# A change to a kernel

A Trainium2 kernel in Tile. Each change is traced through the code before it is run; then its result is given, and at the end why.

## The inputs

From the reference program:

~~~python
D_MODEL = 1024
BATCH = 1
SEQ = 2048
DEPTH = 1
N_MIXERS = 2
N_HEADS = 16
HEAD_DIM = D_MODEL // N_HEADS
KV_LATENT = D_MODEL // 4
IDX_HEADS = 8
IDX_DIM = 64
TOPK_MAX = 256
Q_BLOCK = 128
POOL_WINDOWS = (2, 4, 8, 16)
POOL_GROUPS = len(POOL_WINDOWS)
POOL_GROUP_DIM = D_MODEL // POOL_GROUPS
D_FF = -(-(8 * D_MODEL) // (3 * 256)) * 256
Q_COLS = N_HEADS * HEAD_DIM
QIDX_COLS = IDX_HEADS * IDX_DIM
A_IN_DIM = Q_COLS + KV_LATENT + QIDX_COLS + IDX_DIM + IDX_HEADS
N_A_LAYERS = (DEPTH + N_MIXERS - 1) // N_MIXERS
N_B_LAYERS = DEPTH // N_MIXERS
DEEPNORM_ALPHA = (2 * DEPTH) ** 0.25
DEEPNORM_BETA = (8 * DEPTH) ** -0.25
LN_EPS = 1e-5
RMS_EPS = 1e-6
kernel_name = 'hybrid_dsa_pool_deepnorm'
_drawn_inputs = setup_inputs
def setup_inputs(seed: int = 0) -> dict:
    key = jax.random.key(seed)
    ks = jax.random.split(key, 17)
    nrm = jax.random.normal
    f32 = jnp.float32
    d = D_MODEL
    return {
        'x': nrm(ks[0], (BATCH, SEQ, d), f32),
        'a_w_in': nrm(ks[1], (N_A_LAYERS, d, A_IN_DIM), f32) * d ** -0.5,
        'a_w_uk': nrm(ks[2], (N_A_LAYERS, N_HEADS, KV_LATENT, HEAD_DIM), f32) * KV_LATENT ** -0.5,
        'a_w_uv': nrm(ks[3], (N_A_LAYERS, N_HEADS, KV_LATENT, HEAD_DIM), f32) * KV_LATENT ** -0.5,
        'a_kv_norm_g': 1.0 + 0.02 * nrm(ks[4], (N_A_LAYERS, KV_LATENT), f32),
        'a_w_o': nrm(ks[5], (N_A_LAYERS, Q_COLS, d), f32) * (Q_COLS ** -0.5) * DEEPNORM_BETA,
        'b_w_in': nrm(ks[6], (N_B_LAYERS, d, d), f32) * d ** -0.5,
        'b_w_grp': nrm(ks[7], (N_B_LAYERS, POOL_GROUPS, POOL_GROUP_DIM, POOL_GROUP_DIM), f32) * POOL_GROUP_DIM ** -0.5,
        'b_scale': 1.0 + 0.1 * nrm(ks[8], (N_B_LAYERS, d), f32),
        'b_w_o': nrm(ks[9], (N_B_LAYERS, d, d), f32) * (d ** -0.5) * DEEPNORM_BETA,
        'f_w_gu': nrm(ks[10], (DEPTH, d, 2 * D_FF), f32) * d ** -0.5,
        'f_w_down': nrm(ks[11], (DEPTH, D_FF, d), f32) * (D_FF ** -0.5) * DEEPNORM_BETA,
        'ln_mix_g': 1.0 + 0.02 * nrm(ks[12], (DEPTH, d), f32),
        'ln_mix_b': 0.02 * nrm(ks[13], (DEPTH, d), f32),
        'ln_ffn_g': 1.0 + 0.02 * nrm(ks[14], (DEPTH, d), f32),
        'ln_ffn_b': 0.02 * nrm(ks[15], (DEPTH, d), f32),
    }
def setup_inputs(seed=0):
    import zlib
    import numpy as np
    out = dict(_drawn_inputs(seed))
    spreads = {}
    factors = {'a_kv_norm_g': 8.0,
     'ln_mix_g': 2.771,
     'ln_ffn_g': 8.252,
     'ln_ffn_b': 8.229,
     'ln_mix_b': 6.164}
    for name, (base, spread) in spreads.items():
        noise = np.random.default_rng([zlib.crc32(name.encode()), seed]).standard_normal(out[name].shape)
        drawn = base * np.exp(spread * noise) if base else spread * noise
        out[name] = jnp.asarray(drawn.astype(out[name].dtype))
    for name, factor in factors.items():
        out[name] = (out[name] * factor).astype(out[name].dtype)
    return out
~~~

## The kernel

This version passes the check below. Parts that the changes do not touch are left out, as marked.

~~~python
import itertools
import math
from contextlib import ExitStack
import numpy as np
import concourse.bass as bass
import concourse.tile as tile
from concourse import mybir
from concourse.masks import make_identity
F32 = mybir.dt.float32
F32R = mybir.dt.float32r
F16 = mybir.dt.float16
BF16 = mybir.dt.bfloat16
I32 = mybir.dt.int32
U16 = mybir.dt.uint16
I16 = mybir.dt.int16
I8 = mybir.dt.int8
AF = mybir.ActivationFunctionType
ALU = mybir.AluOpType
AX = mybir.AxisListType
PSUM = bass.MemoryType.PSUM
DRAM = bass.MemoryType.DRAM
P = 128
D = 1024
T = 2048
KT = D // P
H = 16
HD = 64
NPAIR = H // 2
C = 256
IH = 8
TOPK = 256
DFF = 2816
NFF = DFF // P
NB = T // P
QUART = 512
NQUART = T // QUART
BPQ = QUART // P
ALPHA = 2.0 ** 0.25
NEG = -1.0e30
OFF_Q, OFF_C, OFF_QI, OFF_KI, OFF_WI = 0, 1024, 1280, 1792, 1856
WCOLS = 1056
XB = 8
NSM, NAQ, NPT = 14, 2, 4
EARLY = 0, 5, 8
NEV, NRL, NRAW = 3, 2, 2
NHI, NLO = 2, 2
NCS = 4
ORDER = "i0 w0 k0 h0 i1 k1 i2 k2 i3 k3 h3 h2 h1 f0".split()
BITS = {0: ([2], [3]), 1: ([4, 5], [6, 7]), 2: ([8, 9], [10, 11]), 3: ([12, 13], [14, 15])}
def chunks(n):
    assert n <= 1024 and n != 640
    return [(0, n)] if n <= 512 else [(0, 512), (512, n - 512)]
def wide(n):
    if n == 640:
        c = 384
    elif n <= 1024:
        return [(0, n)]
    else:
        c = {1152: 768, 1280: 768, 1408: 896, 1536: 768, 1664: 768, 1792: 896}.get(n, 1024)
    return [(0, c), (c, n - c)]
def trunk(tc, x, w_in, w_uk, w_uv, kv_g, w_o, w_gu, w_down, lm_g, lm_b, lf_g, lf_b, out, stop=99):
# ... lines 62 to 64 left out
    cst = es.enter_context(tc.tile_pool(name="cst", bufs=1))
    dram = es.enter_context(tc.tile_pool(name="dram", bufs=1, space=DRAM))
    class Banks:
        def __init__(self, name, **tags):
            self.tags = tags
            self.name = name
        def __enter__(self):
            self.cm = tc.tile_pool(name=self.name, bufs=1, space=PSUM, reuse_waits="tile")
            self.pool = self.cm.__enter__()
            return self
        def __exit__(self, *a):
            return self.cm.__exit__(*a)
        def __call__(self, tag):
            n, w = self.tags[tag]
            return self.pool.tile([P, 512 * w], F32, name=tag, tag=tag, bufs=n)
    ident = cst.tile([P, P], F32, name="ident")
    make_identity(nc, ident)
    phalf = cst.tile([P, BPQ], F32, name="phalf")
    nc.vector.memset(phalf, -0.5)
    one = cst.tile([P, 1], F32, name="one")
    nc.vector.memset(one, 1.0)
    top2 = cst.tile([P, 1], F32, name="top2")
    nc.gpsimd.memset(top2, 2.0 ** -17 - 2.0)
    it8 = cst.tile([P, 8], F32, name="it8")
    for i in range(8):
        nc.gpsimd.memset(it8[:, i:i + 1], float(i + 1))
    lima = cst.tile([P, NB], F32, name="lima")
    for b in range(NB):
        nc.gpsimd.memset(lima[:, b:b + 1], float(2 * TOPK - 1 - (b + 1) * P))
    sums = {3: cst.tile([P, 4, H], F32, name="sums3")}
    qis = dram.tile([2, IH * HD, T], F32, name="qis")
    qs = dram.tile([NPAIR, 2, P, T], F32, name="qs")
    ks = dram.tile([NPAIR, 2, P, T], F32, name="ks")
    vs = dram.tile([T, D], F32, name="vs")
    os_ = dram.tile([NPAIR, P, T], F32, name="os_")
    rsd = dram.tile([NB, H, P], F32, name="rsd")
    hs = dram.tile([T, D], F32, name="hs")
    ht = [dram.tile([KT, P, QUART], F32, name=f"ht{q}") for q in range(NQUART)]
    gs = [dram.tile([NFF // 2, P, T // 2], F32, name=f"gs{i}") for i in range(7)]
    wkv = dram.tile([4, 2, P, D], F32, name="wkv")
    xs = dram.tile([NQUART, KT, 2, P, QUART], F32, name="xs")
    class Two:
        def __init__(self, first, second):
            self.first, self.second = first, second
        def tile(self, shape, dt, **k):
            return (self.first if k.get("tag") in ("wh", "wl", "wr", "hx01", "hx11", "s2", "s3") else self.second).tile(shape, dt, **k)
    def f(ap):
        return ap.bitcast(F32)
    def col(t, i):
        return t[:, i:i + 1]
    def split_lo(lo, src, hi, eng=None):
        (eng or nc.vector).tensor_tensor(out=lo, in0=src, in1=f(hi), op=ALU.subtract)
    def rsqrt_small(pool, var, eps, scale, tag, w=1, eng=nc.vector):
        v, y, t, z = (pool.tile([P, w], F32, name=tag + c, tag=tag + c, bufs=3) for c in "vytz")
        eng.tensor_scalar(out=v, in0=var, scalar1=scale, scalar2=eps, op0=ALU.mult, op1=ALU.add)
        nc.gpsimd.tensor_tensor(out=y, in0=v, in1=phalf[:, :w], op=ALU.pow)
        if w == 1:
            nc.vector.scalar_tensor_tensor(t, y, v, y, op0=ALU.mult, op1=ALU.mult)
        else:
            eng.tensor_tensor(out=t, in0=y, in1=y, op=ALU.mult)
            eng.tensor_tensor(out=t, in0=t, in1=v, op=ALU.mult)
        eng.tensor_scalar(out=t, in0=t, scalar1=-0.5, scalar2=1.5, op0=ALU.mult, op1=ALU.add)
        eng.tensor_tensor(out=z, in0=t, in1=y, op=ALU.mult)
        return z
    def wview(t, dims):
        n = int(np.prod(dims))
        pat = {2: "p (a b) -> p a b", 3: "p (a b c) -> p a b c"}[len(dims)]
        return t[:, :n].rearrange(pat, **dict(zip("abc", dims)))
    def load_split(pool, tag, dims, loads, nraw=NRAW, nhi=NHI, nlo=NLO, cols=WCOLS):
        raw = pool.tile([P, cols], F32, name=tag + "raw", tag=tag + "raw", bufs=nraw)
        hi = pool.tile([P, cols], F32R, name=tag + "hi", tag=tag + "hi", bufs=nhi)
        lo = pool.tile([P, cols], F32R, name=tag + "lo", tag=tag + "lo", bufs=nlo)
        n = int(np.prod(dims))
        for fn, src in loads:
            nc.sync.dma_start(out=fn(wview(raw, dims)), in_=src)
        nc.gpsimd.tensor_scalar(out=hi[:, :n], in0=raw[:, :n], scalar1=1.0, scalar2=1.0, op0=ALU.mult, op1=ALU.mult)
        split_lo(lo[:, :n], raw[:, :n], hi[:, :n], nc.gpsimd)
        return wview(hi, dims), wview(lo, dims)
    def transposed(pool, bk, tag, src, t0, bufs, natbufs=2, nat=None, spill=None):
        his, los = [], []
        for kt in range(KT):
            if nat is not None:
                if kt % 4 == 0:
                    for a in range(BPQ):
                        nc.sync.dma_start(out=nat[a][:, kt * P:(kt + 4) * P], in_=src[t0 + a * P:t0 + (a + 1) * P, kt * P:(kt + 4) * P])
                xn = [nat[a][:, kt * P:(kt + 1) * P] for a in range(BPQ)]
            else:
                xt = pool.tile([P, BPQ, P], F32, name=tag + "n", tag=tag + "n", bufs=natbufs)
# ... lines 153 to 157 left out
            hi = pool.tile([P, QUART], F32R, name=tag + "h", tag=tag + "h", bufs=bufs)
            lo = pool.tile([P, QUART], F32R, name=tag + "l", tag=tag + "l", bufs=bufs)
            nc.scalar.copy(hi, tp)
            split_lo(lo, tp, hi)
            if spill is not None:
                store.dma_start(out=spill[kt, 0], in_=f(hi))
                store.dma_start(out=spill[kt, 1], in_=f(lo))
# ... lines 165 to 167 left out
    def reloaded(pool, tag, src, bufs):
        his, los = [], []
        for kt in range(KT):
            hi = pool.tile([P, QUART], F32R, name=tag + "h", tag=tag + "h", bufs=bufs)
            lo = pool.tile([P, QUART], F32R, name=tag + "l", tag=tag + "l", bufs=bufs)
            nc.sync.dma_start(out=f(hi), in_=src[kt, 0])
            nc.sync.dma_start(out=f(lo), in_=src[kt, 1])
            his.append(hi)
            los.append(lo)
        return his, los
    def mm3(o, terms):
        n = len(terms)
        for i, (lh, ll, rh, rl) in enumerate(terms):
            nc.tensor.matmul(o, lhsT=lh, rhs=rh, start=(i == 0), stop=False)
            nc.tensor.matmul(o, lhsT=lh, rhs=rl, start=False, stop=False)
            nc.tensor.matmul(o, lhsT=ll, rhs=rh, start=False, stop=(i == n - 1))
    w3 = w_in.rearrange("(kt p) c -> p kt c", p=P)
    class at:
        def __init__(self, p):
            self.new = p
        def __enter__(self):
            self.p = tc.cur_priority
            tc.cur_priority = self.new
        def __exit__(self, *a):
            tc.cur_priority = self.p
    def later():
        return at(tc.cur_priority + 1000000)
    mark = {}
    def kv_weights():
        for i, w in enumerate((w_uk, w_uv)):
            u3 = w.rearrange("h (kt p) d -> p kt h d", p=P)
            for g in range(2):
                raw, hi, lo = S[7 + g][:, :D], S[9][:, :D].bitcast(F32R), S[10][:, :D].bitcast(F32R)
                for k in range(2):
                    nc.sync.dma_start(out=wview(raw, (2, 8, HD))[:, k], in_=u3[:, k, 8 * g:8 * g + 8, :])
                nc.scalar.copy(hi, raw)
                split_lo(lo, raw, hi)
                store.dma_start(out=wkv[2 * i + g, 0], in_=f(hi))
                store.dma_start(out=wkv[2 * i + g, 1], in_=f(lo))
    def kv_load(pp, i):
        hi = pp.tile([P, WCOLS], F32R, name="whi", tag="whi", bufs=NHI)
        lo = pp.tile([P, WCOLS], F32R, name="wlo", tag="wlo", bufs=NLO)
        nc.sync.dma_start(out=f(hi)[:, :D], in_=wkv[i, 0])
        nc.sync.dma_start(out=f(lo)[:, :D], in_=wkv[i, 1])
        return wview(hi, (2, 8, HD)), wview(lo, (2, 8, HD))
    def evac(pe, o, scale, dst, tok):
        hi, lo = (pe.tile([P, QUART], F32R, name=t, tag=t, bufs=NEV) for t in ("evh", "evl"))
        nc.scalar.activation(hi, o, AF.Copy, scale=scale)
        nc.vector.scalar_tensor_tensor(lo, o, scale, f(hi), op0=ALU.mult, op1=ALU.subtract)
        store.dma_start(out=dst[0, :, tok], in_=f(hi))
        store.dma_start(out=dst[1, :, tok], in_=f(lo))
    def proj_tile(pp, bk, xx, loads):
        xh, xl = xx
        wh, wl = load_split(pp, "w", (KT, P), loads)
        o = bk("mm")
        mm3(o, [(wh[:, k, :], wl[:, k, :], xh[k], xl[k]) for k in range(KT)])
        return o
    def index_part(pp, pq, pe, bk, st, t):
# ... lines 226 to 233 left out
        kh = pe.tile([P, QUART], F32R, name="kh", tag="evh", bufs=NEV)
# ... lines 235 to 241 left out
        halves = [load_split(pp, "w", (4, C + IH), [
            (lambda v: v[:, :, 0:C], w3[:, hf * 4:hf * 4 + 4, OFF_C:OFF_C + C]),
            (lambda v: v[:, :, C:C + IH], w3[:, hf * 4:hf * 4 + 4, OFF_WI:OFF_WI + IH])]) for hf in range(2)]
        cth = pq.tile([P, 2, QUART], F32R, name="cth")
        ctl = pq.tile([P, 2, QUART], F32R, name="ctl")
        st["ct"] = cth, ctl
        cs = []
        ss = pq.tile([P, BPQ], F32, name="ss", tag="ss", bufs=2)
        for a in range(BPQ):
# ... lines 251 to 253 left out
            c = pq.tile([P, C + IH], F32, name="cs", tag="cs", bufs=NCS)
# ... lines 255 to 257 left out
            sq = pq.tile([P, C], F32, name="sq", tag="cn", bufs=2)
            nc.scalar.activation(sq, c[:, :C], AF.Square, accum_out=col(ss, a))
        rs = rsqrt_small(pq, ss, 1e-6, 1.0 / C, "rms", BPQ, nc.gpsimd)
        for a in range(BPQ):
            sl = slice(a * P, (a + 1) * P)
            cn = pq.tile([P, C], F32, name="cn", tag="cn", bufs=2)
# ... lines 264 to 271 left out
    def scores(pq, bk, st, b):
        q0 = b * P
        wi = st["wi"][b]
        for h in range(IH):
            if h % 4 == 0:
                qd = pq.tile([P, 2, 4, P], F32R, name="qd", tag="qd", bufs=2)
# ... lines 278 to 281 left out
            for (w0, wn) in wide((b + 1) * P):
                o = bk("sc")
                for (s0, n) in chunks(wn):
                    for c in range(2):
                        nc.tensor.matmul(o[:, s0:s0 + n], lhsT=qd[:, c, h % 4, :], rhs=st["kst"][:, w0 + s0:w0 + s0 + n], start=(c == 0), stop=(c == 1))
                rl = pq.tile([P, 1024], F32, name="rl", tag="rl", bufs=NRL)
                nc.scalar.activation(rl[:, :wn], o[:, :wn], AF.Relu)
                sv = S[b][:, w0:w0 + wn]
                if h == 0:
                    nc.vector.tensor_scalar(out=sv, in0=rl[:, :wn], scalar1=wi[:, 0:1], scalar2=0.0, op0=ALU.mult, op1=ALU.add)
                else:
                    nc.vector.scalar_tensor_tensor(sv, rl[:, :wn], wi[:, h:h + 1], sv, op0=ALU.mult, op1=ALU.add)
        dg = S[b][:, q0:q0 + P]
        nc.gpsimd.affine_select(out=dg, in_=dg, pattern=[[-1, P]], compare_op=ALU.is_ge, fill=NEG, base=0, channel_multiplier=1)
    def heads_part(pp, pe, bk, t, xx):
        t0 = t * QUART
        tok = slice(t0, t0 + QUART)
        if xx is None:
            xx = reloaded(pp, "x", xs[t], XB)
        for j in range(NPAIR):
            o = proj_tile(pp, bk, xx, [(lambda v: v, w3[:, :, j * P:(j + 1) * P])])
            evac(pe, o, 0.125, qs[j], tok)
    def kv_part(pp, pe, bk, st, t):
# ... lines 305 to 314 left out
        for g in range(2):
            wh, wl = kv_load(pp, 2 + g)
            for a in range(BPQ):
# ... lines 318 to 320 left out
                ve = pe.tile([P, 512], F32, name="ve", tag="evl", bufs=NEV)
                nc.scalar.copy(ve, o)
                store.dma_start(out=vs[t0 + a * P:t0 + (a + 1) * P, g * 512:(g + 1) * 512], in_=ve)
    def small(tk, tag, dt=F32, m=1, bufs=2):
        return tk.tile([P, m], dt, name=tag, tag=tag, bufs=bufs)
    rank = cst.tile([P, NB], F32, name="rank")
    thr = cst.tile([P, NB], F32, name="thr")
    def topk_bits(tk, grp, act):
        n = len(grp)
        every = grp + act
        cnt, g, tv = (small(tk, k, F32, n) for k in ("cnt", "g", "t"))
        t = {b: col(tv, i) for i, b in enumerate(grp)}
        for b in act:
            t[b] = small(tk, "ta", F32, 1, 4)
        last = (grp[-1] + 1) * P
        lim = float(last - 2 * TOPK)
        def halves(b):
            v = S[b].bitcast(I16).rearrange("p (l two) -> p l two", two=2)
            return v[:, :, 1], S[b].bitcast(U16).rearrange("p (l two) -> p l two", two=2)[:, :, 0]
        for b in every:
            L = (b + 1) * P
            m = tk.tile([P, T], I32, name="m", tag="big", bufs=2)
            si = S[b].bitcast(I32)
            nc.vector.tensor_scalar(out=m[:, :L], in0=si, scalar1=31, scalar2=0x7fffffff, op0=ALU.arith_shift_right, op1=ALU.bitwise_and)
            nc.vector.tensor_tensor(out=si, in0=si, in1=m[:, :L], op=ALU.bitwise_xor)
        search(tk, grp, lim, cnt, g, tv, lambda b: halves(b)[0], -0.5, 16384.0)
        for b in act:
            nc.gpsimd.memset(t[b], -0.5)
        step = 16384.0
        for _ in range(16):
            for b in act:
                L = (b + 1) * P
                junk = tk.tile([P, T], I8, name="ja", tag="ja", bufs=1)
                ca, ga = small(tk, "ca", F32, 1, 4), small(tk, "ga", F32, 1, 4)
                nc.scalar.activation(junk[:, :L], halves(b)[0], AF.Sign, bias=t[b], scale=-1.0, accum_out=ca)
                nc.scalar.activation(ga, ca, AF.Sign, bias=lima[:, b:b + 1], scale=1.0)
                nc.scalar.activation(t[b], ga, AF.Identity, bias=t[b], scale=-step)
            step /= 2
        m8 = {}
        for b in every:
            L = (b + 1) * P
            lo = tk.tile([P, T], F32, name="lo", tag="big", bufs=2)
            nc.gpsimd.tensor_scalar(out=lo[:, :L], in0=halves(b)[1], scalar1=2.0 ** -16, scalar2=1.0, op0=ALU.mult, op1=ALU.add)
            nc.vector.scalar_tensor_tensor(S[b], halves(b)[0], t[b], lo[:, :L], op0=ALU.subtract, op1=ALU.add)
            junk = tk.tile([P, T], I8, name="ja", tag="ja", bufs=1)
            above = small(tk, "above")
            nc.scalar.activation(junk[:, :L], S[b], AF.Sign, bias=top2, scale=1.0, accum_out=above)
            nc.vector.scalar_tensor_tensor(lo[:, :L], S[b], 2.0, S[b], op0=ALU.is_lt, op1=ALU.mult)
            m8[b] = small(tk, "m8", F32, 8, 4)
            nc.vector.max(out=m8[b], in_=lo[:, :L])
            nc.vector.tensor_scalar(out=col(rank, b), in0=above, scalar1=-0.5, scalar2=TOPK - 0.5 * L, op0=ALU.mult, op1=ALU.add)
            hit = small(tk, "hit", F32, 8, 2)
            nc.vector.scalar_tensor_tensor(hit, it8, col(rank, b), m8[b], op0=ALU.is_equal, op1=ALU.mult, accum_out=col(thr, b))
    def search(tk, blocks, lim, cnt, g, tv, data, start, step):
        nc.vector.memset(tv, start)
        for _ in range(16):
            for i, b in enumerate(blocks):
                L = (b + 1) * P
                junk = tk.tile([P, T], I8, name="jv", tag="jv", bufs=1)
                nc.vector.tensor_scalar(out=junk[:, :L], in0=data(b), scalar1=col(tv, i), scalar2=lim - (L - TOPK),
                                        op0=ALU.is_lt, op1=ALU.add, accum_out=col(cnt, i))
            nc.vector.tensor_scalar(out=g, in0=cnt, scalar1=lim, scalar2=0.5, op0=ALU.is_gt, op1=ALU.subtract)
            nc.vector.scalar_tensor_tensor(tv, g, -2.0 * step, tv, op0=ALU.mult, op1=ALU.add)
            step /= 2
    def topk_rest(tk):
        worst = small(tk, "worst", F32, 1)
        nc.vector.tensor_reduce(out=worst, in_=rank[:, 2:], axis=AX.X, op=ALU.max)
        row = tk.tile([P, T], I8, name="jr", tag="ja", bufs=1)[0:1].bitcast(F32)[:, :P]
        nc.sync.dma_start(out=row, in_=worst)
        wi_ = tk.tile([1, 1], I32, name="worsti", tag="worsti", bufs=1)
        nc.vector.tensor_reduce(out=wi_, in_=row, axis=AX.X, op=ALU.max)
        w = nc.vector.value_load(wi_, min_val=1, max_val=TOPK)
        with tc.If(w > 8):
            cnt, g = small(tk, "cnt2", F32, NB), small(tk, "g2", F32, NB)
            for b0, n in ((2, 2), (4, 4), (8, 4), (12, 4)):
                search(tk, range(b0, b0 + n), float((b0 + n) * P - 2 * TOPK), cnt[:, :n], g[:, :n], thr[:, b0:b0 + n], lambda b: S[b], 1.5 - 2.0 ** -17, 0.25)
        for b in range(2, NB):
            select(tk, b, col(thr, b))
    def select(tk, b, thr):
        L = (b + 1) * P
        sgn, neq, r = (small(tk, "s" + k) for k in ("sgn", "neq", "r"))
        s = tk.tile([P, T], I8, name="s", tag="v16", bufs=2)
        u = tk.tile([P, T], I8, name="u", tag="v16", bufs=2)
        nc.scalar.activation(s[:, :L], S[b], AF.Sign, bias=thr, scale=-1.0, accum_out=sgn)
        nc.scalar.activation(u[:, :L], s[:, :L], AF.Square, accum_out=neq)
        nc.vector.tensor_tensor(out=r, in0=neq, in1=sgn, op=ALU.subtract)
        nc.vector.tensor_scalar(out=r, in0=r, scalar1=0.5, scalar2=-float(TOPK), op0=ALU.mult, op1=ALU.add)
        ft = tk.tile([P, T], F32, name="ft", tag="big", bufs=2)
        nc.vector.tensor_tensor_scan(ft[:, :L], one.broadcast_to([P, L]), u[:, :L], r, op0=ALU.add, op1=ALU.subtract)
        nc.vector.scalar_tensor_tensor(ft[:, :L], s[:, :L], -4096.0, ft[:, :L], op0=ALU.mult, op1=ALU.subtract)
        o0 = T - P - b * P
        nc.vector.scalar_tensor_tensor(S[b], ft[:, :L], 1.0e30, kd[:, o0:o0 + L], op0=ALU.mult, op1=ALU.min)
    def attention(ak, ap, apb, bk, qlo, nk, bnd, early):
        nw = 2 if nk > bnd else 1
        sums_ = sums[b_ // BPQ] if (b_ := qlo // P) == 12 else ak.tile([P, (nk - qlo) // P, H], F32, name=f"sums{b_}")
        sums[b_ // BPQ] = sums_
        ng = (nk - qlo) // 256
        first, second = range(ng // 2), range(ng // 2, ng)
        tasks = [(j, first) for j in range(early)] + [(j, second) for j in range(early)] + [(j, range(ng)) for j in range(early, NPAIR)]
        for j, groups in tasks:
            mark["pair"] = tc.cur_priority
            kk, vv = [], []
            nkt = qlo + 256 * (groups[-1] + 1)
            for i, (k0, k1) in enumerate([(0, min(bnd, nkt)), (bnd, nkt)][:nw]):
                pool, n = (apb, "b") if i else (ak, "a")
                kk.append([])
                for e in range(2):
                    kt_ = pool.tile([P, 1024], F32R, name="kk" + n, tag="kk" + n, bufs=4)
                    for c in range(2):
                        nc.sync.dma_start(out=f(kt_)[c * HD:(c + 1) * HD, :k1 - k0], in_=ks[j, c, e * HD:(e + 1) * HD, k0:k1])
                    kk[i].append(kt_)
            for i, (k0, k1) in enumerate([(0, min(bnd, nkt)), (bnd, nkt)][:nw]):
                pool, n = (apb, "b") if i else (ak, "a")
                v = pool.tile([P, KT, P], F32, name="vv" + n, tag="vv" + n, bufs=2)
                nc.sync.dma_start(out=v[:, :(k1 - k0) // P], in_=vs[k0:k1, j * P:(j + 1) * P].rearrange("(a p) c -> p a c", p=P))
                vv += [v[:, k] for k in range((k1 - k0) // P)]
            for g in groups:
                q0 = qlo + g * 256
                b0 = q0 // P
                pr = {}
                total = sums_[:, g * 2:g * 2 + 2, 2 * j:2 * j + 2]
                su = ak.tile([P, 2, 2, 2], F32, name="su", tag="su", bufs=2) if nw == 2 else total.rearrange("p i (e w) -> p i e w", w=1)
                for e in range(2):
                    slope = float(np.float32(2.0 ** (-8.0 * (2 * j + e + 1) / H)))
                    qd = ak.tile([P, 2, 256], F32R, name="aqd", tag="aqd", bufs=NAQ)
                    for r in range(2):
                        nc.sync.dma_start(out=f(qd)[r * HD:(r + 1) * HD], in_=qs[j, :, e * HD:(e + 1) * HD, q0:q0 + 256].rearrange("c d t -> d c t"))
                    mx = ak.tile([P, 2, nw], F32, name="mx", tag="mx", bufs=4)
                    for i in range(2):
                        L = (b0 + i + 1) * P
                        pr[e, i] = []
                        for wi_, (w0, wn) in enumerate([(0, min(L, bnd)), (bnd, L - bnd)][:nw]):
                            sm = ap.tile([P, 1024], F32, name="sm", tag="sm", bufs=NSM)
                            nc.gpsimd.tensor_scalar(out=sm[:, :wn], in0=S[b0 + i][:, w0:w0 + wn], scalar1=slope, scalar2=1.0, op0=ALU.mult, op1=ALU.mult)
                            pr[e, i].append((w0, wn, sm))
                            first = 512 if wn > 512 else wn
                            off = 0
# ... lines 458 to 460 left out
                            for (s0, n) in [(0, first), (first, wn - first)][:1 + (wn > first)]:
                                for c in range(2):
                                    nc.tensor.matmul(o[:, s0:s0 + n], lhsT=qd[:, c, i * P:(i + 1) * P], rhs=kk[wi_][e][:, s0:s0 + n], start=(c == 0), stop=(c == 1))
                            nc.vector.tensor_tensor_reduce(out=sm[:, :wn], in0=o, in1=sm[:, :wn], scale=-1.0, scalar=mx[:, i, 0:1] if wi_ else 3.0e38,
                                                           op0=ALU.add, op1=ALU.min, accum_out=mx[:, i, wi_:wi_ + 1])
                    for i in range(2):
                        for wi_, (w0, wn, sm) in enumerate(pr[e, i]):
                            nc.scalar.activation(sm[:, :wn], sm[:, :wn], AF.Exp, bias=mx[:, i, nw - 1:nw], scale=-1.0, accum_out=su[:, i, e, wi_:wi_ + 1])
                if nw == 2:
                    nc.vector.tensor_reduce(out=total, in_=su, axis=AX.X, op=ALU.add)
                def prob(e, i, kb):
                    for (w0, wn, sm) in pr[e, i]:
                        if w0 <= kb * P < w0 + wn:
                            return sm[:, kb * P - w0:(kb + 1) * P - w0]
                pcopy = nc.scalar.copy if nk < T else nc.any.tensor_copy
                ob = bk("oc")
                for kb in range(b0 + 2):
                    i0 = 1 if kb == b0 + 1 else 0
                    n = (2 - i0) * P
                    tp = bk("tp")
                    for e in range(2):
                        for i in range(i0, 2):
                            at = e * n + (i - i0) * P
                            nc.tensor.transpose(tp[:, at:at + P], prob(e, i, kb), ident)
                    pt = ak.tile([P, 512], F32, name="pt", tag="pt", bufs=NPT)
                    pcopy(pt[:, :2 * n], tp[:, :2 * n])
                    for e in range(2):
                        nc.tensor.matmul(ob[e * HD:(e + 1) * HD, i0 * P:256], lhsT=vv[kb][:, e * HD:(e + 1) * HD],
                                         rhs=pt[:, e * n:(e + 1) * n], start=(kb == 0), stop=(kb == b0 + 1))
                ot = ak.tile([P, 256], F32, name="ot", tag="ot", bufs=2)
                nc.vector.tensor_copy(ot, ob[:, :256])
                store.dma_start(out=os_[j, :, q0:q0 + 256], in_=ot)
    def inverse_sums(pool, bk, b0, b1):
        n = (b1 - b0) * H
        rs = pool.tile([P, P], F32, name="u1", tag="u1", bufs=1)
        nc.vector.reciprocal(rs[:, :n], sums[b0 // BPQ].rearrange("p b h -> p (b h)"))
        tp = bk("tp")
        nc.tensor.transpose(tp[:n, :P], rs[:, :n], ident)
        nc.vector.tensor_copy(rs[:n], tp[:n, :P])
        store.dma_start(out=rsd[b0:b1].rearrange("b h t -> (b h) t"), in_=rs[:n])
    def ln_consts(pool, g, b, tag, into=None):
        gt, bt = into or (pool.tile([P, D], F32, name=tag + c) for c in "gb")
        nc.sync.dma_start(out=gt, in_=g[0:1, :].broadcast_to([P, D]))
        nc.sync.dma_start(out=bt, in_=b[0:1, :].broadcast_to([P, D]))
        return gt, bt
    def layer_norm(pool, parts, gt, bt, tag, st=None, left=1, fast=False):
        w = D // 2
        if st is None:
            st = pool.tile([P, 2, 6], F32, name=tag + "st", tag=tag + "st", bufs=2)
            nc.vector.bn_stats(st[:, 0, :], parts[0])
        nc.vector.bn_stats(st[:, left, :], parts[left])
        mv = pool.tile([P, 2], F32, name=tag + "mv", tag=tag + "mv", bufs=2)
        nc.vector.bn_aggr(mv, st.rearrange("p a b -> p (a b)"))
        rs = rsqrt_small(pool, mv[:, 1:2], 1e-5, 1.0, tag)
        if fast:
            for i, r in enumerate(parts):
                nc.vector.scalar_tensor_tensor(r, r, mv[:, 0:1], gt[:, i * w:(i + 1) * w], op0=ALU.subtract, op1=ALU.mult)
            for i, r in enumerate(parts):
                nc.vector.scalar_tensor_tensor(r, r, rs, bt[:, i * w:(i + 1) * w], op0=ALU.mult, op1=ALU.add)
            return
        nmr = pool.tile([P, 1], F32, name=tag + "nm", tag=tag + "nm", bufs=2)
        nc.vector.scalar_tensor_tensor(nmr, mv[:, 0:1], -1.0, rs, op0=ALU.mult, op1=ALU.mult)
        for i, r in enumerate(parts):
            cs = slice(i * w, (i + 1) * w)
            nc.scalar.activation(r, r, AF.Identity, bias=nmr, scale=rs)
            nc.vector.tensor_tensor(out=r, in0=r, in1=gt[:, cs], op=ALU.mult)
            (nc.vector if i else nc.gpsimd).tensor_tensor(out=r, in0=r, in1=bt[:, cs], op=ALU.add)
    FASTD = 6, 7
    WOE = 2
    KLAST = 1, 0, 2, 3, 4, 5, 6, 7
    FIRST = 2
    NOT = 4
    def out_proj(fw, pools, bk):
        w3 = w_o.rearrange("(kt p) c -> p kt c", p=P)
        wo = {}
        def wtile(tag):
            return fw.tile([P, 512], F32R, name=tag, tag=tag, bufs=NWP)
        def weights(k):
            if k == 0:
                hi, lo = ([wtile(t) for n in range(2)] for t in ("wh", "wl"))
            elif k == 1:
                both = fw.tile([P, KT, 2 * P], F32, name="wr", tag="wr", bufs=1).bitcast(F32R).rearrange("p (i k) c -> p i (k c)", i=4)
                hi, lo = ([both[:, i], both[:, i + 1]] for i in (0, 2))
            else:
                wp = pools[1]
                hi = wp.tile([P, D], F32R, name=f"woh{k}")
                lo = wp.tile([P, D], F32R, name=f"wol{k}")
                hi, lo = ([t[:, :512], t[:, 512:]] for t in (hi, lo))
            raw = [fw.tile([P, 512], F32, name="hx", tag=f"hx{n}1", bufs=2) for n in range(2)]
# ... lines 550 to 554 left out
        def load(b):
            rows = slice(b * P, (b + 1) * P)
            parts = []
            for k in range(2):
                if b < FIRST:
                    oh, ol = (wtile(t).rearrange("p (j t) -> p j t", j=4) for t in ("wh", "wl"))
                else:
                    oh, ol = (pools[1].tile([P, 4, P], F32R, name=t, tag=t, bufs=2 * NOT) for t in ("oth", "otl"))
                raw = fw.tile([P, 4, P], F32, name="hx", tag=f"hx{k}1", bufs=2)
                inv = fw.tile([P, 4, P], F32, name="inv", tag=f"s{k + 2}", bufs=1)
                ks_ = slice(4 * k, 4 * k + 4)
                nc.sync.dma_start(out=raw, in_=os_[ks_, :, rows].rearrange("j p t -> p j t"))
                for e in range(2):
                    nc.sync.dma_start(out=inv[e * HD:(e + 1) * HD], in_=rsd[b:b + 1].rearrange("b (j e) t -> e b j t", e=2)[e][:, ks_].broadcast_to([HD, 4, P]))
                nc.gpsimd.tensor_tensor(out=raw, in0=raw, in1=inv, op=ALU.mult)
                nc.scalar.copy(oh, raw)
                split_lo(ol, raw, oh, nc.gpsimd)
                parts += [(oh[:, c], ol[:, c]) for c in range(4)]
            return parts
        def norm(b, os2):
            rows = slice(b * P, (b + 1) * P)
            r = [fe.tile([P, 512], F32, name="r", tag="cc", bufs=NCC) for n in range(2)]
            for n in range(2):
                cs = slice(n * 512, (n + 1) * 512)
                nc.sync.dma_start(out=r[n], in_=x[rows, cs])
                nc.vector.scalar_tensor_tensor(r[n], r[n], ALPHA, os2[n], op0=ALU.mult, op1=ALU.add)
            layer_norm(fe, r, gt, bt, "l1", fast=True)
            for n in range(2):
                store.dma_start(out=hs[rows, n * 512:(n + 1) * 512], in_=r[n])
            return r
        def turn(b, r):
            for n in range(2):
                rt = fe.tile([P, 4, P], F32, name="rt", tag=f"u{n + 2}", bufs=1)
                tp = bk("tp")
                for k in range(4):
                    nc.tensor.transpose(tp[:, k * P:(k + 1) * P], r[n][:, k * P:(k + 1) * P], ident)
                nc.scalar.copy(rt, tp.rearrange("p (k t) -> p k t", k=4))
                store.dma_start(out=ht[b // BPQ][4 * n:4 * n + 4, :, b % BPQ * P:(b % BPQ + 1) * P].rearrange("k p t -> p k t"), in_=rt)
        gt = None
        for grp in [range(FIRST)] + [[b] for b in range(FIRST, NB)]:
            if gt is None:
                with at(mark["pair"]):
                    in_ = [load(b) for b in range(FIRST)]
                    for k in range(WOE):
# ... lines 599 to 603 left out
                lm = fe.tile([P, KT, 2 * P], F32, name="wr", tag="wr2", bufs=1).rearrange("p (i k) c -> p i (k c)", i=2)
# ... lines 605 to 630 left out
    def token_parts(fe, fp, half):
        parts = [[None] * 4 for _ in range(7)]
        def put(i, kt, src):
            pool = fe if i < 2 else fp
            hi = pool.tile([P, QUART], F32R, name=f"ch{i}", tag=f"ch{i}", bufs=4)
            lo = pool.tile([P, QUART], F32R, name=f"cl{i}", tag=f"cl{i}", bufs=4)
            nc.scalar.copy(hi, src)
            split_lo(lo, src, hi, nc.gpsimd if kt % 2 else nc.vector)
            parts[i][kt] = hi, lo
        def sub(o, a, b):
            nc.vector.tensor_tensor(out=o, in0=a, in1=b, op=ALU.subtract)
        xs_ = {}
        def load(k, n, kt):
            v = fe.tile([P, QUART], F32, name="hx", tag=f"hx{k}{n}", bufs=2 if n else 4)
            nc.sync.dma_start(out=v, in_=ht[2 * half + n][4 * k + kt])
            xs_[k, n, kt] = v
# ... lines 647 to 666 left out
    def weight_parts(fe, tag, src):
        raw = fe.tile([P, KT, 2 * P], F32, name="wr", tag=tag, bufs=1)
        nc.sync.dma_start(out=raw, in_=src)
        a11, a12, a21, a22 = (raw[:, 4 * k:4 * k + 4, m * P:(m + 1) * P] for m in range(2) for k in range(2))
        s1, s2, s3 = (fe.tile([P, 4, P], F32, name=f"s{i}", tag=f"s{i}", bufs=1) for i in range(1, 4))
        s4 = s1
        def tt(o, a, b, op):
            nc.vector.tensor_tensor(out=o, in0=a, in1=b, op=op)
        out_ = []
        for i, v in enumerate((a11, a12, s2, s3, a22, s1, s4)):
# ... lines 677 to 683 left out
            hi, lo = (fe.tile([P, 512], F32R, name=t, tag=t, bufs=NWP).rearrange("p (k c) -> p k c", k=4) for t in ("wh", "wl"))
# ... lines 685 to 688 left out
    def products(fe, fp, bk, wp_, hp, done, between):
        def prod(i):
            o = bk("mm")
            mm3(o, [(wp_[i][0][:, kt, :], wp_[i][1][:, kt, :], hp[i][kt][0], hp[i][kt][1]) for kt in range(4)])
            return o
        def tmp(tag, bufs):
            return fe.tile([P, QUART], F32, name=tag, tag=tag, bufs=bufs)
        def tt(o, a, b, op=ALU.add):
            nc.vector.tensor_tensor(out=o, in0=a, in1=b, op=op)
            return o
# ... lines 699 to 710 left out
    NWP = 7
    NCC = 7
    def gate_up(fe, fp, bk, before):
        g3 = w_gu.rearrange("(kt p) c -> p kt c", p=P)
        for half in range(2):
# ... lines 716 to 719 left out
            for q in range(NFF // 2):
                c0 = 2 * q * P
                sil, g = {}, {}
                def gate(m, n, c):
                    nc.scalar.activation(c, c, AF.Silu)
                    sil[m, n] = c
                def up(m, n, c):
                    nc.vector.tensor_tensor(out=c, in0=c, in1=sil[m, n], op=ALU.mult)
                    g[m, n] = c
                def keep(i, c):
                    store.dma_start(out=gs[i][q, :, half * QUART:(half + 1) * QUART], in_=c)
# ... lines 731 to 733 left out
                s1, s2, s4 = (fe.tile([P, QUART], F32, name="cc", tag="cc", bufs=NCC) for _ in range(3))
# ... lines 735 to 740 left out
    LAST = [3, 2, 2, 1]
    def down(fe, dp, bk):
        NK = NFF // 2
        NT = NB // 2
# ... lines 745 to 747 left out
        def tile_(tag, bufs, dt=F32):
            return fe.tile([P, 512], dt, name=tag, tag=tag, bufs=bufs)
        def tt(o, a, b, op, eng=nc.vector):
            eng.tensor_tensor(out=o, in0=a, in1=b, op=op)
            return o
        def quadrant(o, k, m, n):
            nc.sync.dma_start(out=o, in_=w_down[(2 * k + m) * P:(2 * k + m + 1) * P, n * 512:(n + 1) * 512])
            return o
        def weights(i, k):
# ... lines 757 to 760 left out
            if i == 5:
                b11, b12 = quadrant(tile_("hx01", 2), k, 0, 0), quadrant(tile_("hx11", 2), k, 0, 1)
                b22[k] = quadrant(dp.tile([P, 512], F32, name=f"b22{k}"), k, 1, 1)
                t1[k] = tt(dp.tile([P, 512], F32, name=f"t1{k}", tag=f"t1{k}"), b12, b11, ALU.subtract)
# ... lines 765 to 774 left out
        def split_weights(i, k):
            w = weights(i, k)
            if i == 2:
                hi = dp.tile([P, 512], F32R, name=f"t1{k}", tag=f"t1{k}")
                lo = tile_("wl", NWP, F32R) if k < NWP else tile_("wh", NWP, F32R)
            else:
                hi, lo = tile_("wh", NWP, F32R), tile_("wl", NWP, F32R)
            nc.scalar.copy(hi, w)
            split_lo(lo, w, hi, nc.gpsimd)
            return hi, lo
        def tokens(s, load, n=512):
            raw = tile_(f"hx{s}0", 4)
            hi, lo = tile_(f"ch{s}", 4, F32R), tile_(f"cl{s}", 4, F32R)
            load(raw)
            nc.scalar.copy(hi[:, :n], raw[:, :n])
            split_lo(lo[:, :n], raw[:, :n], hi[:, :n], nc.gpsimd if s else nc.vector)
            return hi, lo
        def mm(o, g, w, start, stop):
            nc.tensor.matmul(o, lhsT=g[0], rhs=w[0], start=start, stop=False)
            nc.tensor.matmul(o, lhsT=g[0], rhs=w[1], start=False, stop=False)
            nc.tensor.matmul(o, lhsT=g[1], rhs=w[0], start=False, stop=stop)
        def banks(n):
            return [bk("mm" if i < 6 else "tp") for i in range(n)]
        def product(i):
            os2 = banks(NT)
            for k in range(NK):
                w = split_weights(i, k)
                for s in range(2):
                    hi, lo = tokens(s, lambda raw: nc.sync.dma_start(out=raw, in_=gs[i][k, :, s * 512:(s + 1) * 512]))
                    for c in range(4):
                        cs = slice(c * P, (c + 1) * P)
                        mm(os2[4 * s + c], (hi[:, cs], lo[:, cs]), w, k == 0, k == NK - 1)
            return os2
        def rows(half, i):
            b = i + (i // BPQ + half) * BPQ
            return slice(b * P, (b + 1) * P)
        def residual(o, half, i, n):
            r = dp.tile([P, 512], F32, name="hr", tag="hr", bufs=2)
            nc.sync.dma_start(out=r, in_=hs[rows(half, i), n * 512:(n + 1) * 512])
            nc.vector.scalar_tensor_tensor(o, r, ALPHA, o, op0=ALU.mult, op1=ALU.add)
        def stats(half, i, y):
            st[half, i] = dp.tile([P, 2, 6], F32, name=f"st{half}{i}")
            nc.vector.bn_stats(st[half, i][:, half, :], y)
        def finish(half, i, y0, y1):
            layer_norm(dp, [y0, y1], gt, bt, "l2", st[half, i], 1 - half, half == 0 and i in FASTD)
            for n, y in enumerate((y0, y1)):
                store.dma_start(out=out[rows(half, i), n * 512:(n + 1) * 512], in_=y)
        p = product(0)
        u = [dp.tile([P, 512], F32, name=f"du{i}") for i in range(NT)]
# ... lines 824 to 826 left out
        c11 = [tt(tile_("cc", NCC) if i < NCC else dp.tile([P, 512], F32, name=f"dc{i}"), p[i], u[i], ALU.add) for i in range(NT)]
# ... lines 828 to 834 left out
        c21 = [tt(tile_(tag_u3[i], 1) if i < 6 else dp.tile([P, 512], F32, name=f"dv{i}"), p[i], u[i], ALU.add) for i in range(NT)]
        p = product(4)
        c22 = fe.tile([P, KT, 2 * P], F32, name="wr", tag="wr", bufs=1).rearrange("p (i k) c -> p i (k c)", i=4)
        c22b = fe.tile([P, KT, 2 * P], F32, name="wr", tag="wr2", bufs=1).rearrange("p (i k) c -> p i (k c)", i=4)
# ... lines 839 to 853 left out
        w = []
        i0 = 0
        for nb in LAST:
            p = banks(nb)
            jn = 4 // nb
            for k0 in range(0, NK, jn):
                if nb == LAST[0]:
                    w.append(split_weights(2, k0))
                kn = min(jn, NK - k0)
                def load(raw):
                    nc.sync.dma_start(out=raw[:, :kn * nb * P].rearrange("p (k t) -> p k t", k=kn),
                                      in_=gs[2][k0:k0 + kn, :, i0 * P:(i0 + nb) * P].rearrange("k p t -> p k t"))
                hi, lo = tokens(k0 // jn % 2, load, kn * nb * P)
                for k in range(k0, k0 + kn):
                    for c in range(nb):
                        cs = slice(((k - k0) * nb + c) * P, ((k - k0) * nb + c + 1) * P)
                        mm(p[c], (hi[:, cs], lo[:, cs]), w[k], k == 0, k == NK - 1)
            for c in range(nb):
                i = i0 + c
                tt(u[i], p[c], u[i], ALU.add)
                finish(0, i, c11[i], u[i])
            i0 += nb
    def pool(name, side="left"):
        cm = tc.tile_pool(name=name, bufs=1, side=side, reuse_waits="tile")
        opened[name] = cm
        return cm.__enter__()
    def close(*names):
        for n in names:
            opened.pop(n).__exit__(None, None, None)
    opened = {}
    sbp = pool("sbp", "right")
    s1p = pool("s1p")
    tk = pool("tk")
    s0p = pool("s0p")
    S = {}
    for b in range(NB):
        S[b] = (s0p if b < 8 else s1p if b < 12 else sbp).tile([P, (b + 1) * P], F32, name=f"S{b}")
    kd = tk.tile([P, T], F16, name="kd")
    with later():
        kdi = S[NB - 5].bitcast(I32)
        for k in range(2):
            nc.gpsimd.iota(kdi[:, :T // 2], pattern=[[1, T // 2]], base=k * T // 2 - (T - P), channel_multiplier=-1)
            nc.vector.tensor_copy(kd[:, k * T // 2:(k + 1) * T // 2], kdi[:, :T // 2])
        for b in range(2):
            o0 = T - P - b * P
            L = (b + 1) * P
            nc.vector.tensor_copy(S[b], kd[:, o0:o0 + L])
            dg = S[b][:, b * P:L]
            nc.gpsimd.affine_select(out=dg, in_=dg, pattern=[[-1, P]], compare_op=ALU.is_ge, fill=NEG, base=0, channel_multiplier=1)
    with Banks("psb", big=(2, 2)) as big:
        pe = pool("pe")
        pp = pool("pp")
        pq = pool("pq", "right")
        with Banks("psp", tp=(2, 1), mm=(2, 1)) as sml:
            bk = lambda tag: big("big") if tag == "sc" else sml(tag)
            st = {"gb": pq.tile([P, C], F32, name="gb"), "kst": pq.tile([P, T], F32R, name="kst"),
                  "wi": [pq.tile([P, IH], F32, name=f"wi{b}") for b in range(NB)]}
            nc.sync.dma_start(out=st["gb"], in_=kv_g[0:1, :].broadcast_to([P, C]))
            done = {}
            for what, t in ((o[0], int(o[1])) for o in ORDER):
                if what == "i":
                    done[t] = index_part(pp, pq, pe, bk, st, t)
                    for b in range(max(2, t * BPQ), (t + 1) * BPQ):
                        scores(pq, bk, st, b)
                    with later():
                        topk_bits(tk, *BITS[t])
                elif what == "f":
                    with later():
                        topk_rest(tk)
                elif what == "w":
                    kv_weights()
                elif what == "k":
                    kv_part(pp, pe, bk, st, t)
                else:
                    heads_part(pp, pe, bk, t, done[t] if t in (0, 3) else None)
        close("pq", "pp")
        ak = pool("ak", "right")
        ap = pool("ap", "right")
        fw = None
        with Banks("psa", tp=(3, 1), oc=(1, 1)) as sml:
            bk = lambda tag: big("big") if tag == "mm" else sml(tag)
            if stop > 1:
                attention(ak, ap, None, bk, 0, 1024, 1024, EARLY[0])
                inverse_sums(ak, bk, 0, 8)
            close("pe", "s0p")
            apb = pool("apb", "right")
            if stop > 2:
                attention(ak, ap, apb, bk, 1024, 1536, 768, EARLY[1])
                inverse_sums(ak, bk, 8, 12)
            close("tk", "s1p")
            fw = pool("fw")
            if stop > 3:
                attention(ak, ap, apb, bk, 1536, 2048, 1024, EARLY[2])
    if stop > 4:
        with Banks("psf", mm=(6, 1), tp=(2, 1)) as bk:
            pools = []
            wo_ = out_proj(fw, pools, bk)
            next(wo_)
            close("apb", "ap", "ak", "sbp")
            pools += [pool("fe"), pool("wp")]
            fe = Two(fw, pools[0])
# ... lines 955 to 963 left out
    else:
        close("apb", "ap", "ak", "sbp")
    close("fw")
    es.close()
_INS = ['x', 'a_w_in', 'a_w_uk', 'a_w_uv', 'a_kv_norm_g', 'a_w_o', 'f_w_gu', 'f_w_down', 'ln_mix_g', 'ln_mix_b', 'ln_ffn_g', 'ln_ffn_b']
def program(stop=99):
    import concourse.bacc as bacc
    nc = bacc.Bacc("TRN2", target_bir_lowering=False, num_devices=1)
    shapes = dict(x=(T, D), a_w_in=(D, 1864), a_w_uk=(H, C, HD), a_w_uv=(H, C, HD), a_kv_norm_g=(1, C), a_w_o=(D, D),
                  f_w_gu=(D, 2 * DFF), f_w_down=(DFF, D), ln_mix_g=(1, D), ln_mix_b=(1, D), ln_ffn_g=(1, D), ln_ffn_b=(1, D))
    aps = [nc.dram_tensor("in_" + k, shapes[k], F32, kind="ExternalInput").ap() for k in _INS]
    out = nc.dram_tensor("out_0", (T, D), F32, kind="ExternalOutput").ap()
    with tile.TileContext(nc, schedule_with_timeline_sim=True) as tc:
        trunk(tc, *aps, out, stop=stop)
    return nc, shapes
def kernel(**inputs):
    from concourse.bass_utils import run_bass_kernel_spmd
    nc, shapes = program()
    arrays = {"in_" + k: np.ascontiguousarray(inputs[k]).reshape(shapes[k]) for k in _INS}
    r = run_bass_kernel_spmd(nc, [arrays], core_ids=[0])
    return r.results[0]["out_0"].reshape(1, T, D)
~~~

## The check

Each version is built for the chip and then run in the instruction-level simulator with its race detector on. The run must end, and the outputs must be finite and agree with the reference within bounds. A version can fail by a data race, a semaphore race, a deadlock, NaN or inf, wrong values, a read of memory that it has not written, or a refusal by the build. The simulator fills memory that was never written with NaN and refuses most reads of bytes that still belong to an earlier tile. Tile gives a tile its slot at its first write; tiles of one tag take their slots in the order in which the code first writes them, while other ready work may be reordered; a deadlock over slots is found when the kernel is built.

## Change 1, to the kernel above

~~~diff
--- before.py
+++ after.py
@@ -343,7 +343,7 @@
             si = S[b].bitcast(I32)
             nc.vector.tensor_scalar(out=m[:, :L], in0=si, scalar1=31, scalar2=0x7fffffff, op0=ALU.arith_shift_right, op1=ALU.bitwise_and)
             nc.vector.tensor_tensor(out=si, in0=si, in1=m[:, :L], op=ALU.bitwise_xor)
-        search(tk, grp, lim, cnt, g, tv, lambda b: halves(b)[0], -0.5, 16384.0)
+        search(tk, None, grp, lim, cnt, g, tv, lambda b: halves(b)[0], -0.5, 16384.0)
         for b in act:
             nc.gpsimd.memset(t[b], -0.5)
         step = 16384.0
@@ -371,12 +371,14 @@
             nc.vector.tensor_scalar(out=col(rank, b), in0=above, scalar1=-0.5, scalar2=TOPK - 0.5 * L, op0=ALU.mult, op1=ALU.add)
             hit = small(tk, "hit", F32, 8, 2)
             nc.vector.scalar_tensor_tensor(hit, it8, col(rank, b), m8[b], op0=ALU.is_equal, op1=ALU.mult, accum_out=col(thr, b))
-    def search(tk, blocks, lim, cnt, g, tv, data, start, step):
+    def search(tk, junk, blocks, lim, cnt, g, tv, data, start, step):
         nc.vector.memset(tv, start)
+        blocks_junk = junk
         for _ in range(16):
             for i, b in enumerate(blocks):
                 L = (b + 1) * P
-                junk = tk.tile([P, T], I8, name="jv", tag="jv", bufs=1)
+                if blocks_junk is None:
+                    junk = tk.tile([P, T], I8, name="jv", tag="jv", bufs=1)
                 nc.vector.tensor_scalar(out=junk[:, :L], in0=data(b), scalar1=col(tv, i), scalar2=lim - (L - TOPK),
                                         op0=ALU.is_lt, op1=ALU.add, accum_out=col(cnt, i))
             nc.vector.tensor_scalar(out=g, in0=cnt, scalar1=lim, scalar2=0.5, op0=ALU.is_gt, op1=ALU.subtract)
@@ -389,11 +391,11 @@
         nc.sync.dma_start(out=row, in_=worst)
         wi_ = tk.tile([1, 1], I32, name="worsti", tag="worsti", bufs=1)
         nc.vector.tensor_reduce(out=wi_, in_=row, axis=AX.X, op=ALU.max)
-        w = nc.vector.value_load(wi_, min_val=1, max_val=TOPK)
-        with tc.If(w > 8):
-            cnt, g = small(tk, "cnt2", F32, NB), small(tk, "g2", F32, NB)
+        cnt, g = small(tk, "cnt2", F32, NB), small(tk, "g2", F32, NB)
+        junk = tk.tile([P, T], I8, name="jv", tag="jv", bufs=1)
+        with tc.tile_critical(), nc.vector.If(nc.vector.value_load(wi_, min_val=1, max_val=TOPK) > 8):
             for b0, n in ((2, 2), (4, 4), (8, 4), (12, 4)):
-                search(tk, range(b0, b0 + n), float((b0 + n) * P - 2 * TOPK), cnt[:, :n], g[:, :n], thr[:, b0:b0 + n], lambda b: S[b], 1.5 - 2.0 ** -17, 0.25)
+                search(tk, junk, range(b0, b0 + n), float((b0 + n) * P - 2 * TOPK), cnt[:, :n], g[:, :n], thr[:, b0:b0 + n], lambda b: S[b], 1.5 - 2.0 ** -17, 0.25)
         for b in range(2, NB):
             select(tk, b, col(thr, b))
     def select(tk, b, thr):
~~~

### Trace

1. The diff, hunk by hunk.
 - Hunk 1: the call in `topk_bits` passes `None` as a new second argument of `search`; no buffer changes.
 - Hunk 2: `search` takes `junk`, copies it to `blocks_junk`, and calls `tk.tile(... tag="jv", bufs=1)` only if that copy is None.
 - Hunk 3: in `topk_rest`, `cnt2`, `g2` (each [128,16] F32) and one `jv` tile ([128,2048] I8, 2048 bytes per partition) are made before the branch. `tc.If(w > 8)` becomes `tc.tile_critical(), nc.vector.If(nc.vector.value_load(...) > 8)`. The four calls pass `junk`.

2. Hunk 1, argument binding. New order: `tk, junk, blocks, lim, cnt, g, tv, data, start, step`. The call gives `tk, None, grp, lim, cnt, g, tv, lambda, -0.5, 16384.0`: ten for ten. The fallback gives `tk, junk, range(b0, b0 + n), ...`: also ten. Both bind correctly.

3. Hunk 2, the None path. Does `junk` stop being None after the first trip and suppress later tiles? The test reads `blocks_junk`, which stays None, so for BITS[0], grp [2], each of 16 trips makes a fresh `jv` tile, as before. Closed by `blocks_junk = junk`.

4. Hunk 2, the passed path. With one tile reused, trip 1 writes `junk[:, :384]` for b=2, then `junk[:, :512]` for b=3; the last call reaches `junk[:, :2048]` for b=15. The tile is 2048 wide, so it stays in bounds. Nothing reads `junk`; its writes are all on VectorE, whose queue is strict FIFO. No value depends on it.

5. Hunk 3, space and slots. The tags `cnt2`, `g2` and `jv` existed in `tk` with the same shapes and buffer counts, so no byte is added. The first write of the new `jv` tile is inside the critical section; the previous holder is the last search of BITS[3], an earlier VectorE write with no later reader. It can be released before the section is entered. `select` uses `v16` and `big`, so no later `jv` tile waits behind it. No slot cycle appears.

6. Hunk 3, the branch register. Python enters `tc.tile_critical()` first, then evaluates `value_load(wi_)`, so the load is inside the section. `wi_` is written by `tensor_reduce(out=wi_, in_=row, ...)` outside. The critical section is one scheduling unit with outside producers of what it reads, so the edge to `wi_` is a boundary edge. The load and branch are both on Vector, and all instructions of `search` are `nc.vector`, so a branch on one engine covers them. Operands are all SBUF; types are unchanged.

7. Outside inputs and users. The section reads `S[b]`, written by VectorE `scalar_tensor_tensor(S[b], ...)`, and overwrites `thr`, whose earlier writer is the `hit` instruction. `select` then reads `col(thr, b)` on ScalarE. These also cross the boundary of the unit and are drawn on it as a whole. No printed line removes them.

8. Inside the section: which waits went away? Under `tc.If` the body was ordinary Tile code, with dependencies tracked and semaphores made for each pair. `tile_critical` is the construct for custom synchronization: atomic for the scheduler, ordering inside it left to the code. `search` contains no `.then_inc` and no `wait_ge`. So the question is whether VectorE program order alone orders its chain.

9. First call, b0=2, n=2: `lim` = 4·128 − 512 = 0, `tv` = `thr[:, 2:4]`.
 - `nc.vector.memset(tv, start)` writes both columns.
 - The next instruction, b=2, L=384, reads `scalar1=col(tv, 0)` and writes `accum_out=col(cnt, 0)`; `scalar2` = 0 − 128.
 - b=3, L=512, reads `col(tv, 1)`, writes `col(cnt, 1)`; `scalar2` = −256.
 - `tensor_scalar(out=g, in0=cnt, ...)` reads `cnt` directly behind the accumulator write of column 1.
 - `scalar_tensor_tensor(tv, g, ...)` reads `g` directly behind its writer.
 - Trip 2, b=2 reads `col(tv, 0)` as its scalar directly behind that writer.

 All are adjacent read-after-writes on VectorE with no semaphore.

10. Middle and last trips have the same form. For b0=8, n=4, trip 8: four counts, then `g` reads `cnt`, then `tv` reads `g`, then the next count reads `tv`. For b0=12, `lim`=1536, trip 16 ends with the `tv` write. One run of the branch holds 65 + 3·97 = 356 instructions with this chain throughout.

11. Does the engine's DRAIN close it? The Trainium skill's page "VectorE: DVE Perf Modes" states that the DRAIN is not a data-visibility fence: a [P,1] result used as the next op's scalar operand was read stale in every trial without a semaphore. Strict FIFO issue gives start order, not visibility. One intervening DVE op helps only some pairs: `col(cnt, 0)` has the b=3 count between it and its reader, while `col(cnt, 1)`, `g` and `col(tv, 0)` have none. The suspicion stands as an unordered access pair.

12. Is the branch taken? `rank` is the position of the 256th key within its 16-bit bucket, and `wi_` is the maximum over every row of blocks 2 to 15, 1792 rows. A bucket spans 1/256 to 1/128 of the value. With a few hundred to about 400 keys per standard deviation near the threshold, a bucket holds about 2 to 4 keys, more where the row's mean is shifted by `wi`. A rank of 9 or more is a sub-percent event per row, so over 1792 rows some row very likely has it. Parts of `scores` and `index_part` are left out, so this is an estimate.

13. If it is not taken, the register load and branch do nothing else, `thr` keeps the `hit` values, and those are valid with every rank at most 8. The fault then would not be exercised.

14. Weighing. Argument order, slots, bounds and boundary edges close. A remaining fault is the unsynchronised VectorE chain `cnt` → `g` → `tv` → count inside `tile_critical`, met first at the `memset` to `scalar1=col(tv, 0)` pair. It fails as a data race when the branch is taken, which looks likely. A pass remains possible if semaphores are still generated inside the section or the branch stays untaken; neither is shown by a printed line. The forecast is a data race.

Verdict before the run: it fails with a data race (chance of passing: 36 in 100).

### Result

The version failed with a data race.

~~~text
RaceCondition: Single-core race (core 0)
READ(thr_119) without proper synchronization with prior op WRITE(thr_119) which is DVE instruction #691, but this READ is only synchronized with DVE instructions through #690.
Prior Instruction I-6883 : DVE Memset out=[dt.float32@thr_119_set+2:[[16, 128], [1, 2]]] mode=Const constant=1069547456 
Current Instruction I-6884 : DVE TensorScalarPtr out=[dt.int8@jv_6869_set:[[2048, 128], [1, 384]], dt.float32@cnt2_6867_set:[[16, 128], [1, 1]]] in=[dt.float32@S2_134_set:[[384, 128], [1, 384]], dt.float32@thr_119_set+2:[[16, 128], [1, 1]], -128] op0=AluOpType.is_lt reverse0=False op1=AluOpType.add reverse1=False apply_transpose=False is_tensor_scalar_addr=False is_scalar_tensor_tensor=False is_tensor_tensor_scan=False negate_second_output=False 
~~~

## Trying a fix

Step 9 found it: DVE #691 is the `memset` of `thr[:, 2:4]`, and I-6884 is the b=2 count (L=384, `scalar2` -128) reading `thr` column 2, ordered only through #690. The repair must order VectorE completion inside the critical section, including later `cnt`, `g` and `tv` reads.

~~~diff
--- before.py
+++ after.py
@@ -375,4 +375,8 @@
         nc.vector.memset(tv, start)
         blocks_junk = junk
+        def settle():
+            if blocks_junk is not None:
+                nc.vector.drain()
+        settle()
         for _ in range(16):
             for i, b in enumerate(blocks):
@@ -382,6 +386,9 @@
                 nc.vector.tensor_scalar(out=junk[:, :L], in0=data(b), scalar1=col(tv, i), scalar2=lim - (L - TOPK),
                                         op0=ALU.is_lt, op1=ALU.add, accum_out=col(cnt, i))
+                settle()
             nc.vector.tensor_scalar(out=g, in0=cnt, scalar1=lim, scalar2=0.5, op0=ALU.is_gt, op1=ALU.subtract)
+            settle()
             nc.vector.scalar_tensor_tensor(tv, g, -2.0 * step, tv, op0=ALU.mult, op1=ALU.add)
+            settle()
             step /= 2
     def topk_rest(tk):
~~~

A drain after each of the 356 VectorE operations lets its writes finish before the next reads `thr`, `cnt2` or `g2`, and also orders the repeated writes of `junk`. The `None` path gets none. No tile or byte is added, and no semaphore value is left over. The risks are that the race detector does not count a drain as completion, or that a fault at the boundary of the section appears next. A pass is more likely than not. Chance of passing: 77 in 100.

The patched version passed the check.

The pass confirms that explicit drains order the chain inside the critical section; no run tested a drain singly, and the patched version was not run on a chip. It cures the fault and keeps the change, with more order than needed for values: 160 drains follow a count that another count of the same trip follows, and those two share only `junk`, which is never read.

## Why change 1 failed

The deciding rule is the one that step 11 takes from the Trainium skill: the flush after each VectorE instruction does not make a same-engine read-after-write safe. The explicit drain of the patch is another thing: the Trainium skill's page "PSUM — Partial Sum Buffer" says that a drain waits for the engine to go fully idle. Before the change, under `tc.If(w > 8)`, Tile generated the waits. A chip taking the branch would likely be harmed too: the measured case that step 11 cites, a [P,1] result read as the next instruction's scalar, is of the same kind as the `tv` write that the next count reads.

The trace in hindsight. The forecast was right. Steps 8 and 9 decided it: no wait inside the critical section, then the `memset` followed at once by the count reading `col(tv, 0)`. Step 11 tied it to the DRAIN rule.

Step 9 is false in "All are adjacent read-after-writes": b=3 reads `col(tv, 1)` with the b=2 count between it and the memset, and `col(cnt, 0)` has the b=3 count before `g`. Step 11 corrects the second.

Step 12 rested on an estimate over left-out score code; the message does not print the branch value. The result settles step 14's doubt: no semaphore ordered this pair inside the section. The patched version supplies that order with drains, one after each of the 356 instructions that step 10 counts.

To carry over. When code that Tile ordered is moved into `tile_critical`, check each same-engine read-after-write inside it, especially a [P,1] result read as the next VectorE instruction's scalar, for an explicit wait or drain.
